# A change to a kernel

A Trainium2 kernel in Tile for eight cores. Each change is traced through the code before it is run; then its result is given, and at the end why.

## The inputs

From the reference program:

~~~python
D_MODEL = 1024
BATCH = 1
SEQ = 256
DEPTH = 2
HG_HEADS = 4
HG_DK = 64
HG_DV = 64
HG_CHUNK = 64
MLA_HEADS = 4
MLA_Q_RANK = 256
MLA_KV_RANK = 128
MLA_NOPE = 64
MLA_ROPE = 32
MLA_V = 64
MLA_QK = MLA_NOPE + MLA_ROPE
ROPE_BASE = 10000.0
CONV_CH = 256
CONV_K = 31
SB_HEADS = 4
SB_HEAD_DIM = 64
N_BRANCH = 4
BRANCH_W = 256
D_FF = 2816
FFN_CONV_K = 3
ATTN_BLOCK = 128
EPS = 1e-6
IN_COLS = (HG_HEADS * HG_DK, HG_HEADS * HG_DK, HG_HEADS * HG_DV, HG_HEADS * HG_DV,
           MLA_Q_RANK, MLA_KV_RANK, MLA_ROPE,
           2 * CONV_CH,
           SB_HEADS * SB_HEAD_DIM, SB_HEADS * SB_HEAD_DIM, SB_HEADS * SB_HEAD_DIM,
           N_BRANCH * D_MODEL)
D_IN = 4 * 256 + 256 + 128 + 32 + 512 + 3 * 256 + 4 * 1024
kernel_name = "hybrid_gated_parallel_mixer_block"
F32 = jnp.float32
_drawn_inputs = setup_float32
def setup_float32(seed: int = 0) -> dict:
    key = jax.random.key(0)
    ks = jax.random.split(key, 24)
    def nrm(k, shape, scale):
        return jax.random.normal(k, shape, F32) * scale
    def gain(k, shape):
        return 1.0 + 0.1 * jax.random.normal(k, shape, F32)
    res_scale = (2.0 * DEPTH) ** -0.5
    L = DEPTH
    return {
        "x": nrm(ks[0], (BATCH, SEQ, D_MODEL), 1.0),
        "g_mix": gain(ks[1], (L, D_MODEL)),
        "w_in": nrm(ks[2], (L, D_MODEL, D_IN), D_MODEL ** -0.5),
        "lb_logits": nrm(ks[3], (L, HG_HEADS * HG_DK), 0.5),
        "g_hg_out": gain(ks[4], (L, HG_DV)),
        "g_q_lat": gain(ks[5], (L, MLA_Q_RANK)),
        "w_uq": nrm(ks[6], (L, MLA_Q_RANK, MLA_HEADS * MLA_QK), MLA_Q_RANK ** -0.5),
        "g_kv_lat": gain(ks[7], (L, MLA_KV_RANK)),
        "w_ukv": nrm(ks[8], (L, MLA_KV_RANK, MLA_HEADS * (MLA_NOPE + MLA_V)), MLA_KV_RANK ** -0.5),
        "g_qk_q": gain(ks[9], (L, MLA_QK)),
        "g_qk_k": gain(ks[10], (L, MLA_QK)),
        "conv_w": nrm(ks[11], (L, CONV_K, CONV_CH), CONV_K ** -0.5),
        "conv_b": nrm(ks[12], (L, CONV_CH), 0.02),
        "conv_ln_g": gain(ks[13], (L, CONV_CH)),
        "conv_ln_b": nrm(ks[14], (L, CONV_CH), 0.02),
        "w_branch": nrm(ks[15], (L, N_BRANCH, BRANCH_W, D_MODEL), BRANCH_W ** -0.5),
        "w_out": nrm(ks[16], (L, D_MODEL, D_MODEL), D_MODEL ** -0.5 * res_scale),
        "g_ffn": gain(ks[17], (L, D_MODEL)),
        "w_up": nrm(ks[18], (L, D_MODEL, 2 * D_FF), D_MODEL ** -0.5),
        "ffn_conv_w": nrm(ks[19], (L, FFN_CONV_K, 2 * D_FF), FFN_CONV_K ** -0.5),
        "ffn_conv_b": nrm(ks[20], (L, 2 * D_FF), 0.02),
        "w_down": nrm(ks[21], (L, D_FF, D_MODEL), D_FF ** -0.5 * res_scale),
    }
def setup_float32(seed=0):
    import zlib
    import numpy as np
    out = dict(_drawn_inputs(seed))
    spreads = {}
    factors = {'lb_logits': 42.143,
     'g_q_lat': 7.816,
     'g_kv_lat': 4.979,
     'g_qk_q': 7.784,
     'g_qk_k': 7.972,
     'conv_b': 5.632,
     'conv_ln_b': 8.0,
     'ffn_conv_b': 5.069}
    for name, (base, spread) in spreads.items():
        noise = np.random.default_rng([zlib.crc32(name.encode()), seed]).standard_normal(out[name].shape)
        drawn = base * np.exp(spread * noise) if base else spread * noise
        out[name] = __import__('jax').numpy.asarray(drawn.astype(out[name].dtype))
    for name, factor in factors.items():
        out[name] = (out[name] * factor).astype(out[name].dtype)
    return out
def setup_inputs():
    return {k: jnp.asarray(v).astype(jnp.bfloat16) for k, v in setup_float32(0).items()}
~~~

## The kernel

This version passes the check below. Parts that the changes do not touch are left out, as marked.

~~~python
import contextlib
import ml_dtypes
import numpy as np
import concourse.bass as bass
import concourse.tile as tile
from concourse import mybir
BF = mybir.dt.bfloat16
F32 = mybir.dt.float32
F16 = mybir.dt.float16
ALU = mybir.AluOpType
ACT = mybir.ActivationFunctionType
AX = mybir.AxisListType
GROUPS = [list(range(8))]
EPS = 1e-6
S = 256
C_HQ, C_HF, C_HV, C_HG, C_CQ, C_CU, C_SQ, C_SK, C_SV, C_GL = 0, 256, 512, 768, 1024, 1440, 1952, 2208, 2464, 2720
FT = (128, 128, 96)
R96 = float(np.sqrt(96.0))
NH = 448 + 448 + 2
def input_shard_spec():
    return {}
def _tables():
# ... lines 23 to 34 left out
    for l in range(1, 8):
        H = 1 << (l - 1)
        low = [x for x in range(128) if (x // H) % 2 == 0]
        a = np.arange(64)
        same = (a[:, None] // H) == (a[None, :] // H)
# ... lines 40 to 46 left out
def kernel(tc, ins, outs):
# ... lines 48 to 52 left out
    SYNC = mybir.DependencyInfo(mybir.DependencyClass.Sync, mybir.DependencyReason.DATA)
    V, T_, Ac, G = nc.vector, nc.tensor, nc.scalar, nc.gpsimd
    MAN = {mybir.EngineType.PE, mybir.EngineType.DVE, mybir.EngineType.Activation, mybir.EngineType.Pool}
    def bc(ap, n, axis=1):
        sh = list(ap.shape)
        return ap.unsqueeze(axis).to_broadcast(sh[:axis] + [n] + sh[axis:])
# ... lines 59 to 65 left out
    ):
        cur = {}
        @contextlib.contextmanager
        def psum(name, a, m, t):
            with tc.psum_pool(name=name, bufs=1) as pool:
                old = dict(cur)
                cur.update(pool=pool, a=a, m=m, t=t)
                yield
                cur.update(old)
        def ps(shape, dt=F32, tag="a"):
            return cur["pool"].tile(shape, dt, tag=tag, bufs=cur[tag], name="ps_" + tag)
        def dep(d, other):
            tc.add_manual_dep(d.ins, other.ins.name, SYNC, reason="load order")
        chain = []
        def ld(out, in_, depth=3, hold=None):
            d = dma(out=out, in_=in_)
            if len(chain) >= depth:
                dep(d, chain[-depth])
            if hold is not None:
                dep(d, hold)
            chain.append(d)
            return d
        sd = nc.scalar.dma_start
        gd = nc.gpsimd.dma_start
        xtm = wk.tile([128, 2, 1024], BF, name="xtm")
        tI = wt.tile([128, 128], F32, name="tI")
        idf = tI[:]
        rowG = wt.tile([8, 128], BF, name="rowG")
        rowA = wt.tile([3, 128], BF, name="rowA")
        rowF = wt.tile([8, 2, 352], BF, name="rowF")
        rowC = wt.tile([31, 2, 256], BF, name="rowC")
        rowL = wt.tile([6, 128], BF, name="rowL")
        rowQ = wt.tile([2, 128], BF, name="rowQ")
        rowK = wt.tile([2, 128], BF, name="rowK")
        onesb = wt.tile([128, 256], BF, name="onesb")
# ... lines 101 to 112 left out
        gkb = wt.tile([128, 2, 32], BF, name="gkb")
# ... lines 114 to 128 left out
        W = [dict(wp=wt.tile([128, 8, 512], BF, name=f"wp{l}")) for l in range(2)]
        def cols(l, c0, off, n, hold=None):
            d = dma(out=W[l]["wp"][:, :, c0:c0 + n], in_=win[l, :, bass.ds(off, n)].rearrange("(k p) c -> p k c", p=128))
            if hold is not None:
                dep(d, hold)
            return d
        def gate_tiles(l):
            w = W[l]
            w["gl"] = wt.tile([128, 8, 4, 128], BF, name=f"wgl{l}", tag="wgl")
            w["br"] = wt.tile([128, 8, 128], BF, name=f"wbr{l}", tag="wbr")
            w["out"] = wt.tile([128, 8, 128], BF, name=f"wout{l}", tag="wout")
        def load_gl(l, hold=None):
            for n in range(4):
                d = dma(out=W[l]["gl"][:, :, n, :], in_=win[l, :, bass.ds(pid * 128 + (C_GL + 1024 * n), 128)].rearrange("(k p) c -> p k c", p=128))
                if hold is not None:
                    dep(d, hold)
        def br_tiles(l):
            w = W[l]
            w["up"] = wt.tile([128, 8, 2, 352], BF, name=f"wup{l}", tag="wup")
            w["dn"] = wt.tile([128, 3, 1024], BF, name=f"wdn{l}", tag="wdn")
        def load_rest(l, ld):
            w = W[l]
            ld(w["br"][:], ins["w_branch"][l, :, :, bass.ds(pid * 128, 128)].rearrange("n (k p) c -> p (n k) c", p=128))
            ld(w["out"][:], ins["w_out"][l, :, bass.ds(pid * 128, 128)].rearrange("(k p) c -> p k c", p=128))
            for h in range(2):
                for i in range(2):
                    ld(w["up"][:, 4 * i:4 * i + 4, h, :], ins["w_up"][l, 512 * i:512 * i + 512, bass.ds(pid * 352 + 2816 * h, 352)].rearrange("(k p) c -> p k c", p=128))
            ld(w["dn"][:, 0:2, :], ins["w_down"][l, bass.ds(pid * 352, 256), :].rearrange("(k p) c -> p k c", p=128))
            ld(w["dn"][0:96, 2, :], ins["w_down"][l, bass.ds(pid * 352 + 256, 96), :])
        def load_late(here):
            hold = [here]
            def f(o, i):
                d = dma(out=o, in_=i)
                if hold:
                    dep(d, hold.pop())
            load_rest(1, f)
        idb = wt.tile([128, 128], BF, name="idb")
        V.tensor_copy(idb[:], idf)
        onesf = wt.tile([128, 128], F32, name="onesf")
        V.memset(onesf[:], 1.0)
        idh = wt.tile([128, 128], F16, name="idh")
        G.tensor_copy(idh[:], idf)
        id2 = wt.tile([128, 128], F32, name="id2")
        G.tensor_scalar(id2[:], idf, 2.0, None, ALU.mult)
        powc = wt.tile([128, 8], F32, name="powc")
        G.memset(powc[:, 0:6], -0.5)
        G.memset(powc[:, 6:8], 0.5)
        xT = [ex.tile([128, 8, S], BF, name=f"xT{i}") for i in range(2)]
        ub = wt.tile([128, 6, 2 + S], BF, name="ub")
        G.memset(ub[:, :, 0:2], 0.0)
        rb = wt.tile([128, S], F32, name="rb")
        xown = wk.tile([128, 2, 128], BF, name="xown")
        def warm(n):
            pd = ps([128, S], F32, tag="t")
            for _ in range(n):
                T_.matmul(pd[:], onesb[:, 0:128], onesb[:], start=True, stop=True)
        colp = wt.tile([128, 8], F32, name="colp")
        ssx = wk.tile([128, 2], F32, name="ssx")
        junk = wk.tile([128, 1024], BF, name="junk")
        tdum = wk.tile([128, 1], F32, name="tdum")
        Ac.activation(tdum[:], onesf[:, 0:1], ACT.Tanh)
        xps = []
        def x_prep(lo=None):
# ... lines 192 to 200 left out
            X = xT[0]
# ... lines 202 to 213 left out
        cw = wt.tile([128, 2, 2, 31], F32, name="cw")
        def conv_cols(ll):
            ptw = ps([128, 2, 32], BF, tag="t")
            for m in range(2):
                T_.transpose(ptw[:, m, 0:31], rowC[:, ll, 128 * m:128 * m + 128], idb[0:31, 0:31])
            V.tensor_copy(cw[:, ll], ptw[:, :, 0:31])
        def prep_ffn(l):
            w = W[l]
            pt = ps([128, 3, 8], BF, tag="t")
            for m in range(3):
                nc.tensor.transpose(pt[0:FT[m], m, 0:8], rowF[:, l, 128 * m:128 * m + FT[m]], idb[0:8, 0:8])
            fwf = wt.tile([128, 3, 8], F32, name=f"fwf{l}")
            nc.scalar.copy(fwf[:, 0:2, :], pt[:, 0:2, 0:8])
            nc.scalar.copy(fwf[0:96, 2, :], pt[0:96, 2, 0:8])
            w["fwf"] = fwf
        def prep_dg(l):
            w = W[l]
            fwf = w["fwf"]
            dg = wt.tile([128, 3, 6, 128], BF, name=f"dg{l}")
# ... lines 233 to 241 left out
        def keep_warm(rhs, ident, n):
            pd = ps([128, S], F32, tag="t")
            for _ in range(n):
                nc.tensor.matmul(pd[:], ident, rhs, start=True, stop=True)
        def allgather(dst, src, pattern="R p f -> S p R f", rearr=None):
            with tc.collective(replica_groups=GROUPS, shared_outs=[dst], sems=1) as cc:
                (recv,) = cc.sems
                if rearr:
                    inc = cc.remote_dma_broadcast_einops(dst, src, remote_sem=recv, rearrange=rearr)
                else:
                    inc = cc.remote_dma_broadcast_einops(dst, src, remote_sem=recv, repeat=pattern)
                cc.wait_inc(recv, inc, acquire=[dst])
        def send_x(pn, xold, g, dst, sname, pnT=None):
            gh = wk.tile([128, 1], F32, name="gh", bufs=2)
            nc.gpsimd.tensor_scalar(gh[:], g, 0.5, None, ALU.mult)
            xg = wk.tile([128, S], F32, name="xg", bufs=2)
            nc.gpsimd.tensor_scalar(xg[:], xold[:], g, None, ALU.mult)
            xs = ex.tile([128, S], BF, name="xs_" + sname)
            nc.vector.scalar_tensor_tensor(xs[:], pn[:], gh[:], xg[:], ALU.mult, ALU.add)
            x = wk.tile([128, S], F32, name="x_" + sname)
            nc.vector.scalar_tensor_tensor(x[:], pn[:], 0.5, xold[:], ALU.mult, ALU.add)
            sq = wk.tile([128, S], BF, name="xsq", bufs=2)
            sss = ex.tile([128, 2], F32, name="sss_" + sname)
# ... lines 265 to 275 left out
            ssa = ex.tile([128, 8, 2], F32, name="ssa_" + sname)
# ... lines 277 to 283 left out
        def stats_a(sst):
            if len(sst.shape) == 3:
                ss = wk.tile([128, 2], F32, name="ss2", bufs=2)
                V.tensor_reduce(ss[:], sst.rearrange("p r f -> p f r"), AX.X, ALU.add)
                sst = ss[:]
            st = wk.tile([128, 2, 2], F32, name="stc", bufs=2)
            V.tensor_scalar(st[:, :, 1], sst, 1.0 / 1024, EPS, ALU.mult, ALU.add)
            i2 = G.tensor_tensor(st[:, :, 0], st[:, :, 1], powc[:, 0:2], ALU.pow)
            dgr = wk.tile([128, 2, 128], F32, name="dgr")
            return st, dgr, i2
        def stats_d(st, dgr):
            for j in range(2):
                V.tensor_scalar(dgr[:, j, :], idf, st[:, j, 0:1], None, ALU.mult)
        def stats_b(dgr):
            prb = ps([128, S], F32, tag="t")
            for j in range(2):
                T_.matmul(prb[:, 128 * j:128 * j + 128], onesf[:], dgr[:, j, :], start=True, stop=True)
            Ac.copy(rb[:], prb[:])
        def bload(name, l2, shape, dt=BF):
            t = wt.tile(shape, dt, name="p_" + name)
            gd(out=t[:], in_=l2)
            return t
        HALF = lambda h: slice(64 * h, 64 * h + 64)
        PER = [dict() for _ in range(4)]
        def cproj(dst, w, c0, X, k_list, first, last):
            for i, k in enumerate(k_list):
                T_.matmul(dst, w[:, k % 8, c0:c0 + 128], X(k), start=(first and i == 0), stop=(last and i == len(k_list) - 1))
        def arm_mla(l, X, sst, ys, gates, hold, here):
            P_ = PER[0]
# ... lines 313 to 316 left out
            if l == 0:
                P_["ukv"] = wt.tile([128, 2, 256], BF, name="wukv")
                uqx = P_["uq"] = wt.tile([128, 2, 2, 2, 128], BF, name="wuq")
                P_["csk"] = wt.tile([128, 2, 64], F32, name="t_rope")
                P_["msk"] = wt.tile([128, 128], BF, name="t_mla")
                tq = wt.tile([128, S], F32, name="t_rq")
                dma(out=P_["ukv"][:, 0], in_=ins["w_ukv"][0, :, bass.ds(par * 256, 256)])
                def ld_uq(ll):
                    for m in range(2):
                        dma(out=uqx[:, ll, m, :, 0:96], in_=ins["w_uq"][ll, 128 * m:128 * m + 128, bass.ds(par * 192, 192)].rearrange("p (h c) -> p h c", h=2))
# ... lines 327 to 337 left out
            with tc.manual_schedule(engines=MAN), tc.sbuf_pool(name=f"mla{l}", bufs=1) as wk, psum(f"pmla{l}", 2, 2, 2):
                if l == 0:
                    xlo = wk.tile([128, 8, S], BF, name="xlo")
                    x_prep(xlo)
                    warm(8)
                if l == 0:
                    QT = P_["QT"] = wt.tile([128, 2, S], F32, name="QT")
                    gk = P_["gk"] = wt.tile([128, 2, 2, 2, 32], F32, name="gk")
                    gkr = wt.tile([128, 2, 32], F32, name="gkr")
# ... lines 347 to 363 left out
                def mkv(k):
                    T_.matmul(pkv[:], w[:, k % 8, 256:384], xf_(k), start=(k == 0), stop=(k == last))
                def mkr(k):
                    for j in range(2):
                        T_.matmul(pkr[:, j, :], xf_(k)[:, 128 * j:128 * j + 128], w[:, k % 8, 384:416], start=(k == 0 and j == 0), stop=(k == last and j == 1))
                def mq(m, k):
                    T_.matmul(pqs_[m][:], w[:, k % 8, 128 * m:128 * m + 128], xf_(k), start=(k == 0), stop=(k == last))
                if l == 0:
                    colL = P_["colL"] = wt.tile([128, 6], F32, name="colL")
                    colG = wt.tile([128, 4], F32, name="colG")
# ... lines 374 to 380 left out
                    QT = P_["QT"]
# ... lines 382 to 392 left out
                sm = wk.tile([128, 16], F32, name="m_sm")
# ... lines 394 to 404 left out
                cT = wk.tile([128, 768], BF, name="cT")
                cL = wk.tile([128, 768], BF, name="cL")
                cs = wk.tile([128, 768], BF, name="cs")
                KV = slice(512, 768)
                gkv = colL[:, 4 + l:5 + l]
                kr = wk.tile([128, 2, 32], F32, name="kr")
                V.tensor_scalar(cT[:, KV], pkv[:], gkv, None, ALU.mult)
                V.scalar_tensor_tensor(cL[:, KV], pkv[:], gkv, cT[:, KV], ALU.mult, ALU.subtract)
                Ac.copy(kr[:], pkr[:])
                krs = wk.tile([128, 2, 32], F32, name="krs")
                for j in range(2):
                    Ac.activation(krs[:, j, :], pkr[:, j, :], ACT.Square, accum_out=sm[:, 4 + j:5 + j])
                Ac.activation(cs[:, KV], pkv[:], ACT.Square)
                rpk = wk.tile([128, 2, 2, 32], F32, name="rpk")
# ... lines 419 to 421 left out
                kre = wk.tile([128, 2, 32], F32, name="kre")
                G.tensor_tensor(kre[:], rpk[:, 0], rpk[:, 1], ALU.add)
                V.scalar_tensor_tensor(sm[:, 0:2], v_, 96 * EPS, sm[:, 4:6], ALU.mult, ALU.add)
                V.tensor_tensor(sm[:, 0:2], sm[:, 0:2], sm[:, 2:4], ALU.mult)
                pst = ps([128, 8], F32, tag="t")
                for j in range(2):
                    T_.matmul(pst[:, j:j + 1], cs[:, 512 + 128 * j:640 + 128 * j], onesb[:, 0:1], start=True, stop=True)
                pz = ps([128, 2, 256], F32, tag="m")
                for j in range(2):
# ... lines 431 to 433 left out
                for k in range(last + 1):
                    mq(1, k)
                gates(0, [0])
                gql = lambda m: colL[:, 2 * l + m:2 * l + m + 1]
                M = lambda m: slice(256 * m, 256 * m + 256)
                Ac.activation(cT[:, M(0)], pqs_[0][:], ACT.Copy, scale=gql(0))
                Ac.activation(cs[:, M(0)], pqs_[0][:], ACT.Square)
                dk = wk.tile([128, 6], F32, name="dk")
                rk6 = wk.tile([128, 8], F32, name="rk6")
                V.scalar_tensor_tensor(dk[:, 4:6], pst[:, 0:2], 1.0 / 128, sm[:, 12:14], ALU.mult, ALU.add)
                V.tensor_tensor(sm[:, 6:8], sm[:, 0:2], dk[:, 4:6], ALU.mult)
                G.tensor_tensor(dk[:, 4:6], dk[:, 4:6], sm[:, 2:4], ALU.mult)
                G.tensor_tensor(rk6[:, 4:6], dk[:, 4:6], powc[:, 6:8], ALU.pow)
                kred = wk.tile([128, 2, 2, 32], F32, name="kred")
                zsq = wk.tile([128, 2, 2, 64], F32, name="zsq")
                Ac.activation(zsq[:], pz4[:, :, :, 0:64], ACT.Square)
                V.tensor_reduce(v2(dk[:, 0:4]), zsq[:], AX.X, ALU.add)
                V.tensor_tensor(v2(dk[:, 0:4]), v2(dk[:, 0:4]), bc(sm[:, 6:8], 2, 2), ALU.add)
                G.tensor_tensor(rk6[:, 0:4], dk[:, 0:4], powc[:, 0:4], ALU.pow)
                rk = v2(rk6[:, 0:4])
                V.scalar_tensor_tensor(cL[:, M(0)], pqs_[0][:], gql(0), cT[:, M(0)], ALU.mult, ALU.subtract)
                V.tensor_tensor(kred[:], bc(kre[:], 2, 2), bc(bc(rk6[:, 4:6], 32, 2), 2, 2), ALU.mult)
                Ac.activation(cT[:, M(1)], pqs_[1][:], ACT.Copy, scale=gql(1))
                V.scalar_tensor_tensor(cL[:, M(1)], pqs_[1][:], gql(1), cT[:, M(1)], ALU.mult, ALU.subtract)
                Ac.activation(cs[:, M(1)], pqs_[1][:], ACT.Square)
                kf = wk.tile([128, 2, 2, 128], F32, name="kf")
                V.tensor_tensor(kf[:, :, :, 0:64], pz4[:, :, :, 0:64], bc(rk, 64, 3), ALU.mult)
                V.tensor_tensor(kf[:, :, :, 64:128], bc(kred[:].rearrange("p j d f -> p j (d f)"), 2, 2), bc(rk, 64, 3), ALU.mult)
                stats_d(st, dgr)
                e1 = wk.tile([128, 2], F32, name="e1")
                V.reciprocal(e1[:], rk6[:, 4:6])
                V.tensor_tensor(e1[:], e1[:], st[:, :, 0], ALU.mult)
                vm = wk.tile([128, 2, 2, 64], F16, name="vm")
# ... lines 467 to 471 left out
                qT = wk.tile([128, 2, S], F32, name="qT")
                qsq = wk.tile([96, 2, S], BF, name="qsq")
# ... lines 474 to 477 left out
                kT = wk.tile([128, 2, S], F32, name="kT")
# ... lines 479 to 486 left out
                V.tensor_copy(kT[:, 0, :], fl(ptk[:, 0]))
                Ac.copy(kT[:, 1, :], fl(ptk[:, 1]))
                for j in range(2):
                    Ac.activation(vm[:, j], pz4[:, j, :, 64:128], ACT.Copy, scale=e1[:, j:j + 1])
                for j in range(2):
                    for h in range(2):
                        T_.matmul(pst[:, 4 + 2 * j + h:5 + 2 * j + h], qsq[:, h, 128 * j:128 * j + 128], onesb[0:96, 0:1], start=True, stop=True)
                V.scalar_tensor_tensor(sm[:, 10:12], pst[:, 2:4], 96 * EPS / 256, sm[:, 8:10], ALU.mult, ALU.add)
                qd = wk.tile([128, 2, 2], F32, name="qd")
                rq = wk.tile([128, 4], F32, name="rq")
                V.tensor_tensor(qd[:], v2(pst[:, 4:8]), bc(sm[:, 10:12], 2, 2), ALU.add)
                G.tensor_tensor(rq[:], flat(qd[:]), powc[:, 0:4], ALU.pow)
                gates(0, [1])
                if l == 0:
                    sw(1)
                mx = wk.tile([128, 3, 2, 2], F32, name="mx")
                pe = wk.tile([128, 2, 384], F16, name="pe")
                pT = wk.tile([128, 2, 384], F16, name="pT")
                pscs = []
                for h in range(2):
                    psc = ps([128, 384], F32, tag="m" if h else "a")
                    T_.matmul(psc[:, 0:128], idb[:], msk[:], start=True, stop=False)
                    T_.matmul(psc[:, 256:384], idb[:], msk[:], start=False, stop=False)
                    T_.matmul(psc[:, 0:128], qT[:, h, 0:128], kT[:, h, 0:128], start=False, stop=False)
                    T_.matmul(psc[:, 128:256], qT[:, h, 128:256], kT[:, h, 0:128], start=False, stop=False)
                    T_.matmul(psc[:, 256:384], qT[:, h, 128:256], kT[:, h, 128:256], start=False, stop=True)
                    pscs.append(psc)
                SEG = (slice(0, 128), slice(128, 384))
                for h in range(2):
# ... lines 516 to 518 left out
                    for j in range(2):
                        Ac.activation(pe[:, h, SEG[j]], pscs[h][:, SEG[j]], ACT.Exp, scale=rq[:, 2 * j + h:2 * j + h + 1], bias=mx[:, 1, h, j:j + 1], accum_out=mx[:, 2, h, j:j + 1])
                ptp = [None, None]
                stats_b(dgr)
                gates(0, [2, 3])
                gates(1, [0])
                for h in range(2):
                    V.reciprocal(mx[:, 0, h, :], mx[:, 2, h, :])
# ... lines 527 to 531 left out
                    T_.transpose(ptp[h][:, 256:384], pe[:, h, 256:384], idh[:])
                    (V.tensor_copy if h else Ac.copy)(pT[:, h, :], ptp[h][:])
                pom = ps([128, S], F32, tag="a")
                for h in range(2):
                    T_.matmul(pom[HALF(h), :], vm[:, 0, h, :], pT[:, h, 0:256], start=True, stop=False)
                    T_.matmul(pom[HALF(h), 128:256], vm[:, 1, h, :], pT[:, h, 256:384], start=False, stop=True)
                Ac.copy(ys[:], pom[:])
                gates(1, [1, 2, 3])
        def arm_hgrn(l, X, sst, ys, gates, hold, here):
            P_ = PER[1]
            w = W[l]["wp"]
            for c_, o_ in enumerate((C_HF, C_HQ, C_HV, C_HG)):
                cols(l, 128 * c_, par * 128 + o_, 128, hold if c_ == 0 else None)
            if l == 0:
                P_["tab"] = wt.tile([128, NH], BF, name="t_hg")
                dma(out=P_["tab"][:], in_=tabs[3][:, :])
                P_["gho"] = wt.tile([128, 2, 64], BF, name="gho")
                sd(out=P_["gho"][:], in_=ins["g_hg_out"][:, :].partition_broadcast(128))
                lbr = P_["lbr"] = wt.tile([2, 128], BF, name="lbr")
                sd(out=lbr[:], in_=ins["lb_logits"][:, bass.ds(par * 128, 128)])
                load_gl(0)
            msk = P_["tab"][:, 0:448].rearrange("p (a b) -> p a b", a=7)
            perm = P_["tab"][:, 448:896].rearrange("p (a b) -> p a b", a=7)
            hmask = P_["tab"][:, 896:898]
            Xf = lambda k: X[:, k, :]
            if l == 1:
                load_late(here)
            with tc.manual_schedule(engines=MAN), tc.sbuf_pool(name=f"hgrn{l}", bufs=1) as wk, psum(f"phgrn{l}", 2, 2, 2):
# ... lines 560 to 563 left out
                pf, pqh = [ps([128, S], F32, tag="a")[:] for _ in range(2)]
                cproj(pf, w, 0, Xf, range(8), True, True)
                cproj(pqh, w, 128, Xf, range(4), True, False)
                stats_b(dgr)
                cproj(pqh, w, 128, Xf, range(4, 8), False, True)
                ptv = ps([128, 2, 256], F32, tag="m")
                for j in range(2):
                    for k in range(8):
                        T_.matmul(ptv[:, j, :], X[:, k, 128 * j:128 * j + 128], w[:, k, 256:512], start=(k == 0), stop=(k == 7))
                rh = wk.tile([128, 2], F32, name="rh")
                V.tensor_scalar(rh[:], st[:, :, 0], 0.5, None, ALU.mult)
                th = wk.tile([128, S], F32, name="th")
                V.tensor_tensor(th[:], pf, rb[:], ALU.mult)
                Ac.activation(th[:], th[:], ACT.Tanh, scale=0.5)
                hh = wk.tile([128, S], F32, name="hh")
                V.scalar_tensor_tensor(hh[:], pqh, 0.5, rb[:], ALU.mult, ALU.mult)
                tq = wk.tile([128, S], F32, name="tq")
                Ac.activation(tq[:], hh[:], ACT.Tanh)
                lb = P_.get("lb")
                PBs = [wk.tile([128, 2, S], F16, name=f"PB{i}") for i in range(3)]
                QK = wk.tile([128, 2, S], F16, name="QK")
                G.memset(PBs[0][:, 0, :], 1.0)
                f = PBs[0][:, 1, :]
                if l == 0:
                    V.tensor_scalar(f, th[:], 0.5, 0.5, ALU.mult, ALU.add)
                else:
                    V.tensor_scalar(f, th[:], lb[:, 5:6], lb[:, 4:5], ALU.mult, ALU.add)
                Ac.activation(QK[:, 0, :], f, ACT.Copy, scale=-1.0, bias=1.0)
                V.scalar_tensor_tensor(QK[:, 1, :], tq[:], 1.0, hh[:], ALU.add, ALU.mult)
                vv = wk.tile([128, 2, 128], BF, name="h_vv")
                tg = wk.tile([128, 2, 128], F32, name="tg")
                pvg = wk.tile([128, 2, 128], F32, name="pvg")
                tot = wk.tile([128, 7, 128], F16, name="tot")
                KQ = wk.tile([128, 8, 2, 128], BF, name="KQ")
                def lu(ap, H):
                    v = ap.rearrange("p (b t h) -> p b t h", t=2, h=H)
                    return v[:, :, 0, :], v[:, :, 1, :]
                def at(ap, off, dims):
                    return bass.AP(tensor=ap.tensor, offset=ap.offset + off, ap=[ap.ap[0]] + dims)
                tv = f
                tots = []
                for lv in range(1, 8):
                    tp = (tots[-1] if tots else f).rearrange("p (b t) -> p b t", t=2)
                    tots.append(tot[:, lv - 1, 0:128 >> (lv - 1)])
                    G.tensor_tensor(tots[-1], tp[:, :, 0], tp[:, :, 1], ALU.mult)
                qk = wk.tile([128, S], BF, name="qk")
                G.tensor_tensor(qk[:], QK[:, 1, :], QK[:, 0, :], ALU.mult)
                for lv in range(1, 9):
                    H = 1 << (lv - 1)
# ... lines 613 to 615 left out
                    PB, PN = PBs[(lv - 1) % 3], PBs[lv % 3]
                    if lv < 8:
                        i_m = V.tensor_tensor(at(PN[:], 0, halves), at(PB[:], 0, halves), at(tv, 1, [[-1, 2], [2, nb], [0, H]]), ALU.mult)
                        i_c = Ac.copy(at(PN[:], H, others), at(PB[:], H, others))
                        tc.declare_no_dep(i_c.ins, i_m.ins.name, reason="disjoint elements")
                        tv = tots[lv - 1]
                    V.tensor_tensor(KQ[:, lv - 1].rearrange("p c (b h) -> p c b h", h=H), at(QK[:], 0, halves), at(PB[:], 0, halves), ALU.mult)
                    if lv == 1:
                        for j in range(2):
                            Ac.activation(vv[:, j, :], ptv[:, j, 0:128], ACT.Copy, scale=st[:, j, 0:1])
                    if lv == 1:
                        vp = wk.tile([128, 2, 7, 64], BF, name="vp")
                        pvps = []
                        for j in range(2):
                            pvp = ps([128, 7, 64], F32, tag="t")
                            for i in range(7):
                                for h in range(2):
                                    T_.matmul(pvp[HALF(h), i, :], perm[:, i, :], vv[:, j, HALF(h)], start=True, stop=True)
                            pvps.append(pvp)
                        pA4 = ps([128, 2, 4, 64], F32, tag="a")
                        pA7 = ps([128, 2, 3, 64], F32, tag="m")
                        am = wk.tile([128, 2, 7, 64], BF, name="am")
                        amr = wk.tile([128, 2, 4, 64], BF, name="amr")
                    if lv == 5:
                        pdg = ps([128, 2, 2], F32, tag="t")
                        for j in range(2):
                            T_.matmul(pdg[:, j, :], qk[:, 128 * j:128 * j + 128], hmask, start=True, stop=True)
                    if lv < 8:
                        for j in range(2):
                            for h in range(2):
                                T_.matmul(pA4[HALF(h), j, lv - 1, :] if lv < 5 else pA7[HALF(h), j, lv - 5, :], KQ[HALF(h), lv - 1, 0, 64 * j:64 * j + 64], KQ[HALF(h), lv - 1, 1, 64 * j:64 * j + 64], start=True, stop=True)
                    else:
                        pA8 = [ps([128, 128], F32, tag=t_) for t_ in "at"]
                        for h in range(2):
                            T_.matmul(pA8[h][:], KQ[HALF(h), 7, 0, :], KQ[HALF(h), 7, 1, :], start=True, stop=True)
                    if lv in (4, 5):
                        Ac.copy(vp[:, lv - 4], pvps[lv - 4][:])
                    if lv == 7:
                        dg4 = wk.tile([128, 2, 2], F32, name="dg4")
                        Ac.copy(dg4[:], pdg[:])
                        vd = wk.tile([128, 2, 2, 64], BF, name="vd")
                        G.tensor_tensor(vd[:], vv[:].rearrange("p j (h v) -> p j h v", h=2), bc(dg4[:], 64, 3), ALU.mult)
                    if lv in (7, 8):
                        j = lv - 7
                        Ac.activation(tg[:, j, :], ptv[:, j, 128:256], ACT.Tanh, scale=rh[:, j:j + 1])
                        Ac.activation(pvg[:, j, :], ptv[:, j, 128:256], ACT.Copy, scale=rh[:, j:j + 1])
                    q_ = lv - 1 if l == 1 else lv - 4
                    if 0 <= q_ < (5 if l == 1 else 2):
                        gates(q_ // 4, [q_ % 4])
                    if lv == 6:
                        Ac.copy(amr[:], pA4[:])
                        G.tensor_tensor(am[:, :, 0:4], amr[:], bc(msk[:, 0:4], 2), ALU.mult)
                V.tensor_tensor(am[:, :, 4:7], pA7[:], bc(msk[:, 4:7], 2), ALU.mult)
                a8 = wk.tile([128, 2, 128], BF, name="a8")
                for h in range(2):
                    V.tensor_copy(a8[:, h, :], pA8[h][:])
                sg = wk.tile([128, 2, 128], F32, name="sg")
                V.scalar_tensor_tensor(sg[:], tg[:], 1.0, pvg[:], ALU.add, ALU.mult)
                sg2 = wk.tile([128, 4, 64], F32, name="sg2")
                V.tensor_tensor(sg2[:].rearrange("p (j h) v -> p j h v", j=2), sg[:].rearrange("p j (h v) -> p j h v", h=2), bc(bc(P_["gho"][:, l, :], 2), 2), ALU.mult)
                if l == 0:
                    ptl = ps([128, 2], BF, tag="t")
                    T_.transpose(ptl[:], P_["lbr"][:], idb[0:2, 0:2])
                    lb = wt.tile([128, 6], F32, name="lb")
                    V.tensor_copy(lb[:, 0:2], ptl[:])
                    V.tensor_tensor(lb[:, 2:3], lb[:, 1:2], lb[:, 0:1], ALU.subtract)
                    Ac.activation(lb[:, 3:4], lb[:, 2:3], ACT.Tanh, scale=0.5)
                    V.tensor_scalar(lb[:, 4:5], lb[:, 3:4], 0.25, 0.75, ALU.mult, ALU.add)
                    V.tensor_scalar(lb[:, 5:6], lb[:, 3:4], -0.25, 0.25, ALU.mult, ALU.add)
                    P_["lb"] = lb
                oT = ps([128, S], F32, tag="a")
# ... lines 687 to 689 left out
                for lv in range(1, 8):
                    H = 1 << (lv - 1)
                    for j in range(2):
                        for h in range(2):
                            o_ = lu(oT[HALF(h), 128 * j:128 * j + 128], H)[1]
                            T_.matmul(o_, vp[HALF(h), j, lv - 1, :], am[HALF(h), j, lv - 1, :], start=False, stop=False)
                for h in range(2):
                    T_.matmul(oT[HALF(h), 128:256], vv[:, 0, HALF(h)], a8[:, h, :], start=False, stop=True)
                osq = wk.tile([128, S], BF, name="osq")
                Ac.activation(osq[:], oT[:], ACT.Square)
                oS = wk.tile([128, S], F32, name="oS")
                Ac.copy(oS[:], oT[:])
                poss = ps([128, 2, 2], F32, tag="t")
                for j in range(2):
                    T_.matmul(poss[:, j, :], osq[:, 128 * j:128 * j + 128], hmask, start=True, stop=True)
                if l == 1:
                    gates(1, [1, 2])
                ot = wk.tile([128, 2, 4], F32, name="ot")
                V.tensor_scalar(ot[:, 0, :], flat(poss[:]), 1.0 / 64, EPS, ALU.mult, ALU.add)
                G.tensor_tensor(ot[:, 1, :], ot[:, 0, :], powc[:, 0:4], ALU.pow)
                gs = wk.tile([128, 4, 64], BF, name="gs")
                V.tensor_tensor(gs[:], sg2[:], bc(ot[:, 1, :], 64, 2), ALU.mult)
                pgT = ps([128, S], BF, tag="t")
                for j in range(2):
                    T_.transpose(pgT[:, 128 * j:128 * j + 128], gs[:, 2 * j:2 * j + 2, :].rearrange("p h v -> p (h v)"), idb[:])
                V.tensor_tensor(ys[:], oS[:], pgT[:], ALU.mult)
                if l == 0:
                    gates(0, [2, 3])
                    gates(1)
                else:
                    gates(1, [3])
        def arm_sb(l, X, sst, ys, gates, hold, here):
            P_ = PER[2]
            w = W[l]["wp"]
            for c_, o_ in enumerate((C_SK, C_SQ, C_SV)):
                cols(l, 128 * c_, par * 128 + o_, 128, hold if c_ == 0 else None)
            if l == 0:
                P_["tab"] = wt.tile([128, 384], BF, name="t_sb")
                dma(out=P_["tab"][:], in_=tabs[1][:, :])
                load_gl(0)
                P_["zer"] = wt.tile([128, S], BF, name="zer")
                G.memset(P_["zer"][:], 0.0)
            tab, zer = P_["tab"], P_["zer"]
            SEG = (slice(0, 128), slice(128, 384))
            if l == 1:
                load_late(here)
            with tc.manual_schedule(engines=MAN), tc.sbuf_pool(name=f"sb{l}", bufs=1) as wk, psum(f"psb{l}", 2, 2, 2):
# ... lines 737 to 740 left out
                pkq = [ps([128, S], F32, tag="a") for _ in range(2)]
                cproj(pkq[0][:], w, 0, lambda k: X[:, k, :], range(8), True, True)
                stats_b(dgr)
                cproj(pkq[1][:], w, 128, lambda k: X[:, k, :], range(8), True, True)
                skT = wk.tile([128, S], BF, name="skT")
                V.tensor_tensor(skT[:], pkq[0][:], rb[:], ALU.mult)
                sqT = wk.tile([128, S], BF, name="sqT")
                Ac.copy(sqT[:], pkq[1][:])
                r16 = wk.tile([128, 2], F32, name="r16")
                V.tensor_scalar(r16[:], st[:, :, 0], 0.0625, None, ALU.mult)
                tz = wk.tile([128, 2, 384], F32, name="tz")
                bm = wk.tile([128, 2, 384], F32, name="bm")
                um = wk.tile([128, 2, 384], F32, name="um")
                Pw = wk.tile([128, 2, 386], F32, name="Pw")
                ww = wk.tile([128, 2, 384], BF, name="ww")
                wT = wk.tile([128, 2, 384], BF, name="wT")
                vv = wk.tile([128, 2, 128], BF, name="s_vv")
# ... lines 758 to 760 left out
                for h in range(2):
                    pz = ps([128, 384], F32, tag="m")
                    for j in range(2):
                        T_.matmul(pz[:, SEG[j]], sqT[HALF(h), 128 * j:128 * j + 128], skT[HALF(h), 0:128 * (j + 1)], start=True, stop=True)
                    for j in range(2):
                        Ac.activation(tz[:, h, SEG[j]], pz[:, SEG[j]], ACT.Tanh, scale=r16[:, j:j + 1])
                ptv = ps([128, 2, 128], F32, tag="a")
                for j in range(2):
                    for k in range(8):
                        T_.matmul(ptv[:, j, :], X[:, k, 128 * j:128 * j + 128], w[:, k, 256:384], start=(k == 0), stop=(k == 7))
                for j in range(2):
                    Ac.activation(vv[:, j, :], ptv[:, j, :], ACT.Copy, scale=st[:, j, 0:1])
                gates(0)
                gates(1, [0])
                for h in range(2):
                    V.scalar_tensor_tensor(bm[:, h, :], tz[:, h, :], 1.0, tab[:], ALU.add, ALU.mult)
                    Ac.activation(um[:, h, :], bm[:, h, :], ACT.Copy, scale=-1.0, bias=1.0)
                for h in range(2):
                    V.tensor_tensor_scan(Pw[:, h, 129:385][:, ::-1], um[:, h, 128:384][:, ::-1], zer[:, 0:256], 1.0, ALU.mult, ALU.add)
                    V.tensor_tensor_scan(Pw[:, h, 0:128][:, ::-1], um[:, h, 0:128][:, ::-1], zer[:, 0:128], 1.0, ALU.mult, ALU.add)
                    V.tensor_tensor(ww[:, h, 0:128], bm[:, h, 0:128], Pw[:, h, 1:129], ALU.mult)
                    V.tensor_tensor(ww[:, h, 128:384], bm[:, h, 128:384], Pw[:, h, 130:386], ALU.mult)
                    ptw = ps([128, 384], BF, tag="t")
                    for b in range(3):
                        T_.transpose(ptw[:, 128 * b:128 * b + 128], ww[:, h, 128 * b:128 * b + 128], idb[:])
                    Ac.copy(wT[:, h, :], ptw[:])
                pos_ = ps([128, S], F32, tag="a")
                for h in range(2):
                    T_.matmul(pos_[HALF(h), :], vv[:, 0, HALF(h)], wT[:, h, 0:256], start=True, stop=False)
                    T_.matmul(pos_[HALF(h), 128:256], vv[:, 1, HALF(h)], wT[:, h, 256:384], start=False, stop=True)
                Ac.copy(ys[:], pos_[:])
                gates(1, [1, 2, 3])
        def arm_conv(l, X, sst, ys, gates, hold, here):
            P_ = PER[3]
# ... lines 795 to 799 left out
            if l == 0:
                P_["cb"] = wt.tile([1, 2, 256], BF, name="cb")
                sd(out=P_["cb"][:], in_=ins["conv_b"][:, :].unsqueeze(0))
                lnb = wt.tile([128, 2, 2, 256], BF, name="lnb")
# ... lines 804 to 806 left out
                P_["u"] = wt.tile([128, 2, 192], BF, name="u")
# ... lines 808 to 812 left out
            with tc.manual_schedule(engines=MAN), tc.sbuf_pool(name=f"conv{l}", bufs=1) as wk, psum(f"pconv{l}", 2, 2, 2):
# ... lines 814 to 829 left out
                for m in range(2):
                    for g in (1, 0):
                        cproj(pga[m][:, g, :], w, 256 * g + 128 * m, Xw, range(8), True, True)
                rbw = wk.tile([128, 160], F32, name="rbw")
                V.tensor_scalar(rbw[:], rb[:, bass.ds(par * 96, 160)], 0.5, None, ALU.mult)
                cg = wk.tile([128, 2, 160], F32, name="cg")
                ca = wk.tile([128, 2, 160], F32, name="ca")
                for m in range(2):
                    V.tensor_tensor(cg[:, m], pga[m][:, 1, :], rbw[:], ALU.mult)
                    Ac.activation(cg[:, m], cg[:, m], ACT.Tanh)
                    V.tensor_tensor(ca[:, m], pga[m][:, 0, :], rbw[:], ALU.mult)
                for m in range(2):
                    V.scalar_tensor_tensor(u[:, m, bass.ds(par * (-32) + 32, 160)], cg[:, m], 1.0, ca[:, m], ALU.add, ALU.mult)
                if l == 0:
                    build_taps(0, cw0, 30, 40, V)
                    build_taps(0, cw0, 50, 62, Ac)
                if l == 0:
                    gates(0)
                pcc = ps([128, 2, 128], F32, tag="m")
                T_.matmul(flat(pcc[:]), onesb[0:1, 0:128], P_["cb"][:, l, :], start=True, stop=False)
                for m in range(2):
                    for tap in range(31):
                        T_.matmul(pcc[:, m, :], u[:, m, 2 + tap:130 + tap], cdg[l][:, m, tap, :], start=False, stop=(m == 1 and tap == 30))
                if l == 0:
                    cln = wt.tile([128, 2, 2, 256], F32, name="cln")
# ... lines 855 to 857 left out
                cln = P_["cln"]
                gates(*((0,) if l == 1 else (1, [0, 1])))
                pcf = flat(pcc[:])
                bs = wk.tile([128, 6], F32, name="bs")
                V.bn_stats(bs[:], pcf)
                mv = wk.tile([128, 4], F32, name="mv")
                V.bn_aggr(mv[:, 0:2], bs[:])
                V.tensor_scalar(mv[:, 2:3], mv[:, 1:2], 1e-5, None, ALU.add)
                G.tensor_tensor(mv[:, 3:4], mv[:, 2:3], powc[:, 0:1], ALU.pow)
                xn = wk.tile([128, 256], F32, name="xn")
                V.scalar_tensor_tensor(xn[:], pcf, mv[:, 0:1], cln[:, 0, l, :], ALU.subtract, ALU.mult)
                V.scalar_tensor_tensor(xn[:], xn[:], mv[:, 3:4], cln[:, 1, l, :], ALU.mult, ALU.add)
                tn = wk.tile([128, 256], F32, name="tn")
                Ac.activation(tn[:], xn[:], ACT.Tanh)
                yc = wk.tile([128, 256], BF, name="yc")
                V.scalar_tensor_tensor(yc[:], tn[:], 1.0, xn[:], ALU.add, ALU.mult)
                ptc = ps([128, 2, 128], BF, tag="t")
                for m in range(2):
                    T_.transpose(ptc[:, m, :], yc[:, 128 * m:128 * m + 128], idb[:])
                Ac.copy(ys[:], flat(ptc[:]))
                gates(*((1,) if l == 1 else (1, [2, 3])))
        cdg = [wt.tile([128, 2, 31, 128], BF, name=f"cdg{i}") for i in range(2)]
        cw1 = cw[:, 1]
        def build_taps(ll, cw, lo, hi, eng):
            for e in range(lo, hi):
                m, tap = e // 31, e % 31
                sc, o_ = cw[:, m, tap:tap + 1], cdg[ll][:, m, tap, :]
                if eng is Ac:
                    Ac.activation(o_, idb[:], ACT.Copy, scale=sc)
                else:
                    eng.tensor_scalar(o_, idb[:], sc, None, ALU.mult)
        sst = ssx[:]
        xr = None
        hold = None
        for l in range(2):
            w = W[l]
            X = xT[0]
            ys = ex.tile([128, S], F16, name="ys", bufs=1)
# ... lines 896 to 901 left out
            def gate_mm(n2, parts=range(4)):
                for part in parts:
                    n = part // 2
                    for k in range(4 * (part % 2), 4 * (part % 2) + 4):
                        T_.matmul(pgs[n2][:, n, :], w["gl"][:, k, 2 * n2 + n, :], X[:, k, :], start=(k == 0), stop=(k == 7))
# ... lines 907 to 909 left out
            if l == 1:
                load_gl(1, hold)
                here = Ac.copy(ssc[:], flat(sst))
            args = (l, X, sst, ys, gate_mm, hold, here)
            KA, KB, KC, KD = (0, 3, 1, 2)
# ... lines 915 to 925 left out
            if l == 0:
                ssc = wk.tile([128, 16], F32, name="ssc")
# ... lines 928 to 932 left out
            ye = ex.tile([128, 8, S], F16, name="ye", bufs=1)
            allgather(ye[:], ys[:])
            tgl = wk.tile([128, 4, S], F32, name="tgl")
            def gate_out(n2):
                tg_ = tgl[:, 2 * n2:2 * n2 + 2, :]
                V.tensor_tensor(tg_, pgs[n2], bc(rb[:], 2), ALU.mult)
                Ac.activation(tg_, tg_, ACT.Tanh, scale=0.5)
            gate_out(0)
# ... lines 941 to 943 left out
            mg = wk.tile([128, 4, S], F16, name="mg")
# ... lines 945 to 952 left out
            ms = ex.tile([128, S], F16, name="ms", bufs=1)
            Ac.copy(ms[:], pm_[:])
            if l == 0:
                xr = wk.tile([128, S], F32, name="xr")
# ... lines 957 to 960 left out
                colc = wt.tile([128, 3], F32, name="colc")
# ... lines 962 to 969 left out
            me = ex.tile([128, 8, S], F16, name="me", bufs=1)
# ... lines 971 to 986 left out
            hid = wk.tile([128, 3, S], BF, name="hid")
            fwf = w["fwf"]
            ai = ex.tile([128, 8, S], BF, name="ai", bufs=1)
# ... lines 990 to 1000 left out
            def conv(m):
                n = FT[m]
                tp = wk.tile([128, S], F32, name="tp", bufs=3)
                nc.gpsimd.tensor_scalar(tp[0:n], ub[0:n, 2 * m + 1, 0:S], fwf[0:n, m, 3:4], fwf[0:n, m, 7:8], ALU.mult, ALU.add)
                pcv = ps([128, 2, S], F32, tag="t" if m == 2 else "m")
                for h in (1, 0):
                    for tap in range(h, 3):
                        nc.tensor.matmul(pcv[0:n, h, :], w["dg"][0:n, m, 3 * h + tap, 0:n], ub[0:n, 2 * m + h, tap:tap + S], start=(tap == h), stop=(tap == 2))
                return tp, pcv
            gfs, tfs = [], []
            def gate(m, tp, pcv):
                n = FT[m]
                gf = wk.tile([128, S], F32, name="gf", bufs=3)
                nc.vector.tensor_tensor(gf[0:n], pcv[0:n, 1, :], tp[0:n], ALU.add)
                tf = wk.tile([128, S], F32, name="tf", bufs=3)
                nc.scalar.activation(tf[0:n], gf[0:n], ACT.Tanh, scale=0.5)
                gfs.append(gf)
                tfs.append(tf)
            def value(m, pcv):
                n = FT[m]
                sf = wk.tile([128, S], F32, name="sf", bufs=2)
                nc.vector.scalar_tensor_tensor(sf[0:n], tfs[m][0:n], 1.0, gfs[m][0:n], ALU.add, ALU.mult)
                nc.vector.scalar_tensor_tensor(hid[0:n, m, :], pcv[0:n, 0, :], fwf[0:n, m, 6:7], sf[0:n], ALU.add, ALU.mult)
# ... lines 1024 to 1031 left out
            def down(m):
                n = FT[m]
                for d in range(8):
                    nc.tensor.matmul(pds[d // 2][:, d % 2, :], w["dn"][0:n, m, 128 * d:128 * d + 128], hid[0:n, m, :], start=(m == 0 and d % 2 == 0), stop=(m == 2 and d % 2 == 1))
# ... lines 1036 to 1041 left out
            ao = ex.tile([128, 8, S], BF, name="ao", tag="ye", bufs=1)
# ... lines 1043 to 1057 left out
            else:
                xt = ex.tile([128, 2, 128], BF, name="xt")
# ... lines 1060 to 1065 left out
                xe = ex.tile([128, 2, 1024], BF, name="xe", tag="me", bufs=1)
# ... lines 1067 to 1071 left out
~~~

## The check

Each version is built for the chip and then run in the instruction-level simulator with its race detector on. The run must end, and the outputs must be finite and agree with the reference within bounds. A version can fail by a data race, a semaphore race, a deadlock, NaN or inf, wrong values, a read of memory that it has not written, or a refusal by the build. The simulator fills memory that was never written with NaN and refuses most reads of bytes that still belong to an earlier tile. Tile gives a tile its slot at its first write; tiles of one tag take their slots in the order in which the code first writes them, while other ready work may be reordered; a deadlock over slots is found when the kernel is built.

## Change 1, to the kernel above

~~~diff
--- before.py
+++ after.py
@@ -621,9 +621,17 @@
                         tv = tots[lv - 1]
                     V.tensor_tensor(KQ[:, lv - 1].rearrange("p c (b h) -> p c b h", h=H), at(QK[:], 0, halves), at(PB[:], 0, halves), ALU.mult)
                     if lv == 1:
+                        pA4 = ps([128, 2, 4, 64], F32, tag="a")
+                        pA7 = ps([128, 2, 3, 64], F32, tag="m")
+                        am = wk.tile([128, 2, 7, 64], BF, name="am")
+                        amr = wk.tile([128, 2, 4, 64], BF, name="amr")
+                    if lv == 5:
+                        pdg = ps([128, 2, 2], F32, tag="a")
+                        for j in range(2):
+                            T_.matmul(pdg[:, j, :], qk[:, 128 * j:128 * j + 128], hmask, start=True, stop=True)
+                    if lv == 3:
                         for j in range(2):
                             Ac.activation(vv[:, j, :], ptv[:, j, 0:128], ACT.Copy, scale=st[:, j, 0:1])
-                    if lv == 1:
                         vp = wk.tile([128, 2, 7, 64], BF, name="vp")
                         pvps = []
                         for j in range(2):
@@ -632,14 +640,6 @@
                                 for h in range(2):
                                     T_.matmul(pvp[HALF(h), i, :], perm[:, i, :], vv[:, j, HALF(h)], start=True, stop=True)
                             pvps.append(pvp)
-                        pA4 = ps([128, 2, 4, 64], F32, tag="a")
-                        pA7 = ps([128, 2, 3, 64], F32, tag="m")
-                        am = wk.tile([128, 2, 7, 64], BF, name="am")
-                        amr = wk.tile([128, 2, 4, 64], BF, name="amr")
-                    if lv == 5:
-                        pdg = ps([128, 2, 2], F32, tag="t")
-                        for j in range(2):
-                            T_.matmul(pdg[:, j, :], qk[:, 128 * j:128 * j + 128], hmask, start=True, stop=True)
                     if lv < 8:
                         for j in range(2):
                             for h in range(2):
@@ -648,31 +648,26 @@
                         pA8 = [ps([128, 128], F32, tag=t_) for t_ in "at"]
                         for h in range(2):
                             T_.matmul(pA8[h][:], KQ[HALF(h), 7, 0, :], KQ[HALF(h), 7, 1, :], start=True, stop=True)
-                    if lv in (4, 5):
-                        Ac.copy(vp[:, lv - 4], pvps[lv - 4][:])
                     if lv == 7:
                         dg4 = wk.tile([128, 2, 2], F32, name="dg4")
                         Ac.copy(dg4[:], pdg[:])
                         vd = wk.tile([128, 2, 2, 64], BF, name="vd")
+                        for j in range(2):
+                            Ac.copy(vp[:, j], pvps[j][:])
                         G.tensor_tensor(vd[:], vv[:].rearrange("p j (h v) -> p j h v", h=2), bc(dg4[:], 64, 3), ALU.mult)
-                    if lv in (7, 8):
-                        j = lv - 7
-                        Ac.activation(tg[:, j, :], ptv[:, j, 128:256], ACT.Tanh, scale=rh[:, j:j + 1])
-                        Ac.activation(pvg[:, j, :], ptv[:, j, 128:256], ACT.Copy, scale=rh[:, j:j + 1])
                     q_ = lv - 1 if l == 1 else lv - 4
-                    if 0 <= q_ < (5 if l == 1 else 2):
+                    if 0 <= q_ < (4 if l == 1 else 1):
                         gates(q_ // 4, [q_ % 4])
-                    if lv == 6:
+                    if lv == 5:
                         Ac.copy(amr[:], pA4[:])
                         G.tensor_tensor(am[:, :, 0:4], amr[:], bc(msk[:, 0:4], 2), ALU.mult)
+                for j in range(2):
+                    Ac.activation(tg[:, j, :], ptv[:, j, 128:256], ACT.Tanh, scale=rh[:, j:j + 1])
+                    Ac.activation(pvg[:, j, :], ptv[:, j, 128:256], ACT.Copy, scale=rh[:, j:j + 1])
                 V.tensor_tensor(am[:, :, 4:7], pA7[:], bc(msk[:, 4:7], 2), ALU.mult)
                 a8 = wk.tile([128, 2, 128], BF, name="a8")
                 for h in range(2):
                     V.tensor_copy(a8[:, h, :], pA8[h][:])
-                sg = wk.tile([128, 2, 128], F32, name="sg")
-                V.scalar_tensor_tensor(sg[:], tg[:], 1.0, pvg[:], ALU.add, ALU.mult)
-                sg2 = wk.tile([128, 4, 64], F32, name="sg2")
-                V.tensor_tensor(sg2[:].rearrange("p (j h) v -> p j h v", j=2), sg[:].rearrange("p j (h v) -> p j h v", h=2), bc(bc(P_["gho"][:, l, :], 2), 2), ALU.mult)
                 if l == 0:
                     ptl = ps([128, 2], BF, tag="t")
                     T_.transpose(ptl[:], P_["lbr"][:], idb[0:2, 0:2])
@@ -703,10 +698,14 @@
                 for j in range(2):
                     T_.matmul(poss[:, j, :], osq[:, 128 * j:128 * j + 128], hmask, start=True, stop=True)
                 if l == 1:
-                    gates(1, [1, 2])
+                    gates(1, [0, 1, 2])
                 ot = wk.tile([128, 2, 4], F32, name="ot")
                 V.tensor_scalar(ot[:, 0, :], flat(poss[:]), 1.0 / 64, EPS, ALU.mult, ALU.add)
                 G.tensor_tensor(ot[:, 1, :], ot[:, 0, :], powc[:, 0:4], ALU.pow)
+                sg = wk.tile([128, 2, 128], F32, name="sg")
+                V.scalar_tensor_tensor(sg[:], tg[:], 1.0, pvg[:], ALU.add, ALU.mult)
+                sg2 = wk.tile([128, 4, 64], F32, name="sg2")
+                V.tensor_tensor(sg2[:].rearrange("p (j h) v -> p j h v", j=2), sg[:].rearrange("p j (h v) -> p j h v", h=2), bc(bc(P_["gho"][:, l, :], 2), 2), ALU.mult)
                 gs = wk.tile([128, 4, 64], BF, name="gs")
                 V.tensor_tensor(gs[:], sg2[:], bc(ot[:, 1, :], 64, 2), ALU.mult)
                 pgT = ps([128, S], BF, tag="t")
@@ -714,7 +713,7 @@
                     T_.transpose(pgT[:, 128 * j:128 * j + 128], gs[:, 2 * j:2 * j + 2, :].rearrange("p h v -> p (h v)"), idb[:])
                 V.tensor_tensor(ys[:], oS[:], pgT[:], ALU.mult)
                 if l == 0:
-                    gates(0, [2, 3])
+                    gates(0, [1, 2, 3])
                     gates(1)
                 else:
                     gates(1, [3])
~~~

### Trace

1. The hunks in order.
   - lv 1: `pA4` (tag "a"), `pA7` ("m"), `am` and `amr` are now made first.
   - lv 5: `pdg` goes from tag "t" to "a" and sits ahead of the lv 3 block.
   - lv 3: the `vv` activations, `vp` and the `pvps` matmuls (tag "t", two tiles) move here from lv 1.
   - lv 7: both `Ac.copy(vp[:, j], pvps[j][:])` move here from lv 4 and 5. The `tg` and `pvg` activations leave lv 7/8 and go after the loop.
   - Gates: the loop issues 4 parts (l=1) or 1 part (l=0). The later calls become `gates(1, [0, 1, 2])` and `gates(0, [1, 2, 3])`.
   - `amr`/`am[:, :, 0:4]` move from lv 6 to lv 5.
   - `sg` and `sg2` move behind `ot`.

2. Names and first reads, by level.
   - lv 1 makes `pA4` and `pA7`, and the `lv < 8` matmul writes `pA4[HALF(h), j, 0, :]`.
   - lv 3 writes `vv[:, 0]` and `vv[:, 1]` from `ptv[:, j, 0:128]`, and only then do the `perm` matmuls read `vv`.
   - lv 5 makes `pdg`; lv 7 reads it.
   - `pvps` and `vp` exist from lv 3 and are used at lv 7.
   - Does anything read `vv` at lv 1 or 2? The loop's readers are the `pvp` matmuls and `vd` at lv 7, so nothing does.
   - After the loop, `vv[:, 0, HALF(h)]` is read, much later.

3. Is `pA4` complete when copied at lv 5? The condition `if lv < 5` sends lv 1, 2, 3 and 4 to `pA4` columns 0 to 3, for both j and both halves. Each matmul has M=64, so 128 partitions × 512 fp32 are covered, one 2 KiB bank. At lv 5 the matmuls go to `pA7[..., 0, :]`, another bank. `Ac.copy(amr[:], pA4[:])` therefore reads only written words, and no TensorE write to that bank is still to come from this tile. Tile orders the copy after those writes.

4. Tag "a", two slots, called a0 and a1, by first write.
   - `pf` takes a0 and `pqh` takes a1. Their readers are `V.tensor_tensor(th[:], pf, ...)` and the `hh` instruction, both before the loop.
   - `pA4` at lv 1 can take a0.
   - `pdg` at lv 5 takes a1, which `hh` released.
   - `pA8[0]` at lv 8 needs a0. The last access of `pA4` is the `amr` copy at lv 5.
   - `oT` after the loop needs a1. The last access of `pdg` is `Ac.copy(dg4[:], pdg[:])` at lv 7.
   - Every release precedes its taker in code order, and the arm's four compute engines are under `tc.manual_schedule(engines=MAN)`. With each dependency pointing backwards, no cycle forms on this tag.
   - At the old lv 6 place the `amr` copy would also precede lv 8, so the margin is wider now.

5. Tag "t", two slots.
   - The `stats_b` tile is read by `Ac.copy(rb[:], prb[:])` before the loop. Lines 560 to 563 are left out and might use this tag too, but the change does not touch them.
   - At lv 3 `pvps[0]` and `pvps[1]` take both slots. Who needs tag "t" before they are freed? Formerly `pdg` did at lv 5. With the copies at lv 7, a `pdg` in "t" would have waited on a later instruction, but it now uses "a", so this suspicion closes.
   - The next taker is `pA8[1]` at lv 8, the "t" of `"at"`. Both copies of `pvps` are at lv 7, before it.
   - For l=0, `ptl` takes the slot of `pvps[1]`. `poss` takes that of `pA8[1]`, freed by `V.tensor_copy(a8[:, h, :], pA8[h][:])`. `pgT` takes `ptl`'s slot, whose last reader is `V.tensor_copy(lb[:, 0:2], ptl[:])`.
   - For l=1 there is no `ptl`: `poss` takes `pvps[1]`'s slot, and `pgT` takes `pA8[1]`'s.

6. Tag "m": `ptv` and `pA7` fill the two slots. No third "m" tile is printed in this arm, so holding `ptv` until the `tg` activations after the loop blocks nothing. `ptv` was wholly written before the loop, `[128, 2, 256]` fp32 in one bank, and no later instruction writes it.

7. PSUM bank conflicts. `pvp` is 7×64=448 fp32, 1792 bytes, one bank each. The copies at lv 7 read banks last written at lv 3. At the same time TensorE may write `pA7` or, at lv 8, `pA8`. `pA8[1]` reuses a `pvps` bank, but its first write is held by the release of that tile. The two row tiles h=0 and h=1 of lv 8 go to one "a" bank and one "t" bank, so they stay apart as the Trainium skill asks of different row tiles. In the lv < 8 matmuls the two row tiles write different halves, that is, different quadrants.

8. `has_written` bits. `pdg` has two `start=True` matmuls on disjoint columns with no accumulation between them, so clearing the bank's bits is harmless; per the Trainium skill, only the bits are cleared and the data stays. The `pA4`, `pA7` and `pvp` matmuls are single groups too. `oT` lands on `pdg`'s bank. Its opening matmuls (687 to 689) are left out and unchanged, and the printed ones that follow have `start=False`, as before.

9. Are the gate groups still whole? `gate_mm` uses `n = part // 2`, with k 0–3 or 4–7.
   - l=1: `q_` = 0, 1, 2, 3 at lv 1 to 4 gives `gates(0, [0])` to `gates(0, [3])`. At lv 5 `q_`=4 fails `< 4`, so `gates(1, [0])` is missing there. The later call `[0, 1, 2]` supplies it, then `[3]`.
   - l=0: lv 4 gives `gates(0, [0])`, and lv 5 issues nothing. Later come `[1, 2, 3]` and all of `gates(1)`.
   - Each part occurs once and in order, so `start` at k=0 precedes every addition. Part 2 clears the bits only after n=0 is complete.
   - The definition of `pgs` (896 to 901) is left out. Matmuls for other tiles run in between, but those have tiles of their own.

10. Moved Activation and Vector reads. `tg` and `pvg` for j = 0, 1 read `rh[:, j:j + 1]`, written before the loop. `sg` reads `tg` and `pvg` after both have been written, and `sg2` is read first by `gs`, just below. On VectorE, `ot` now precedes `sg`. The only wait this adds is for `poss`, which depends on `oT`, and neither depends on `sg`. No loop of waits arises.

11. Operand legality. Pool reads `amr` and `msk`, `vv` and `dg4`, all SBUF. `sg` has two SBUF inputs starting at partition 0. The `vp` copies have shape `[128, 7, 64]` on both sides. Tile sizes and dtypes are unchanged, so SBUF space does not grow.

12. `declare_no_dep` still names only `i_c` and `i_m` of one level, and the `PBs` ring of three is untouched. At lv 7 Pool computes `vd` from `vv` (lv 3) and `dg4` (just before it). The values of all products stay the same; only their times move.

13. Weighing: no fault was found. The riskiest new arrangement is both `pvps` tiles holding tag "t" from lv 3 to lv 7. It is closed by moving `pdg` to `tag="a"` and by the copies at lv 7 standing before `pA8` at lv 8. The remaining risk lies in the left-out lines. The forecast is that the version passes.

Verdict before the run: it passes the check (chance of passing: 94 in 100).

### Result

The version passed the check.

## Why change 1 passed

A near version deadlocked:

~~~text
concourse.bass_interp.DeadlockException: Deadlock detected!
Tile ps_t_1087 (needed by I-1088, InstMatmult from kernel.py::631) is waiting for a slot of tag 't' of pool 'phgrn0' (bufs=2); all of that tag's slots are held by ps_t_1039, ps_t_1054.
If the tiles on a line above must be live at the same time, raise bufs= for their tag or give some of them another tag.
Core 0, ins I-1089, InstMatmult from kernel.py::631 deadlocked waiting for instruction I-1088, InstMatmult from kernel.py::631 to start in instruction I-1089
Core 0, ins I-1090, InstMatmult from kernel.py::646 deadlocked waiting for instruction I-1089, InstMatmult from kernel.py::631 to start in instruction I-1090
[cut]
~~~

From that version to this one:

~~~diff
--- before.py
+++ after.py
@@ -627,5 +627,5 @@
                         amr = wk.tile([128, 2, 4, 64], BF, name="amr")
                     if lv == 5:
-                        pdg = ps([128, 2, 2], F32, tag="t")
+                        pdg = ps([128, 2, 2], F32, tag="a")
                         for j in range(2):
                             T_.matmul(pdg[:, j, :], qk[:, 128 * j:128 * j + 128], hmask, start=True, stop=True)
~~~

The easiest break was tag "t", which has two slots in this arm. From lv 3 both belong to the `pvps` tiles, and their only readers, `Ac.copy(vp[:, j], pvps[j][:])`, now stand at lv 7. Any third "t" tile first written between those levels must wait for a copy that comes later in code order. The line that prevents it is `pdg = ps([128, 2, 2], F32, tag="a")`: at lv 5 it takes the slot that `pqh` left after `hh`, while `pA4` holds the other.

The near version differs only in that line, with `tag="t"`. Its message says `ps_t_1087` waits for a slot of tag 't' of pool 'phgrn0' held by `ps_t_1039` and `ps_t_1054`, and that I-1088, a matmul, cannot start. These are, by the code, `pdg` and the two `pvps` tiles. The cycle likely closes on the Activation engine, whose order is kept under `manual_schedule`: `Ac.copy(dg4[:], pdg[:])` stands before the `vp` copies, needs `pdg`, and so keeps the slots from being freed.

The rule, from the message and the code: where an engine's order is kept under `manual_schedule`, a tile must not need a slot whose releasing copy stands, on that engine, behind a reader of that same tile.

On a chip. No chip run of this version is shown, and a pass in the simulator leaves that open.

The trace in hindsight. Step 5 decided it: a `pdg` in "t" "would have waited on a later instruction, but it now uses "a"". The near run confirms the slot wait; the step did not spell out that `Ac.copy(dg4[:], pdg[:])` precedes the `vp` copies.

Step 10 is false in "The only wait this adds is for `poss`". For l = 0, `sg` now also follows `V.tensor_copy(lb[:, 0:2], ptl[:])` and the `lb[:, 4:5]` instruction, which need the `ptl` transpose and an Activation Tanh. Neither depends on `sg`, so no loop arises.

Steps 5, 8 and 9 touched left-out lines (560 to 563, 687 to 689, and the definition of `pgs`). The pass settles their doubts for the checker.

To carry over. When a change delays the copies that free a two-slot PSUM tag, list every tile of that tag first written between the allocation and the copies, and check whether the copies stand behind a reader of that tile on their engine.
